# A change to a kernel

A Trainium2 kernel in raw Bass. Each change is traced through the code before it is run; then its result is given, and at the end why.

## The inputs

From the reference program:

~~~python
D_MODEL = 1024
BATCH = 1
SEQ = 512
DEPTH = 2
HEAD_DIM = 64
H_A = 8
KV_RANK = 128
H_IDX = 8
D_IDX = 64
TOPK_MAX = 256
H_B = 8
Q_BLOCK = 128
N_BUCKETS = 32
T5_MAX_DIST = 128
G_C = 8
CHUNK = 128
C_WIDTH = G_C * HEAD_DIM
G_D = 8
D_WIDTH = G_D * HEAD_DIM
CONV_W = 3
D_FF = 2816
N_EVEN = (DEPTH + 1) // 2
N_ODD = DEPTH // 2
ALPHA = (2.0 * DEPTH) ** 0.25
BETA = (8.0 * DEPTH) ** -0.25
LN_EPS = 1e-5
EVEN_WIDTHS = (H_A * HEAD_DIM, KV_RANK, H_IDX * D_IDX, D_IDX, H_IDX,
               H_B * HEAD_DIM, H_B * HEAD_DIM, H_B * HEAD_DIM, H_B)
ODD_WIDTHS = (C_WIDTH, C_WIDTH, D_WIDTH, D_WIDTH, D_WIDTH)
EVEN_PROJ = sum(EVEN_WIDTHS)
ODD_PROJ = sum(ODD_WIDTHS)
EVEN_MIX = H_A * HEAD_DIM + H_B * HEAD_DIM
ODD_MIX = C_WIDTH + D_WIDTH
DEPTH_2 = 1
CTX_LEN = 256
GRID_W = 64
ATT_HEADS = 8
ATT_KV_HEADS = 2
ATT_GROUP = ATT_HEADS // ATT_KV_HEADS
ATT_HEAD_DIM = 64
ATT_WIDTH = ATT_HEADS * ATT_HEAD_DIM
ATT_KV_WIDTH = ATT_KV_HEADS * ATT_HEAD_DIM
ROPE_THETA = 10000.0
def setup_inputs(seed=0):
    out = dict(first_inputs(seed))
    for name, value in second_inputs(seed + 1).items():
        if name != "x":
            out[name + "_2"] = value
    return out
def setup_inputs(seed=0):
    import zlib
    import numpy as np
    out = dict(_drawn_inputs(seed))
    spreads = {}
    factors = {'rel_bias': 3.224,
     'od_sgu_g': 8.0,
     'od_sgu_b': 3.558,
     'ctx_2': 6.271,
     'c_ctx_2': 2.825,
     'b_mod_2': 2.71,
     'g_norm1_2': 8.0,
     'g_q_2': 8.0,
     'g_k_2': 8.0,
     'lb_raw_2': 8.0,
     'g_hg_2': 8.0,
     'g_norm2_2': 8.0,
     'g_final_2': 2.732}
    for name, (base, spread) in spreads.items():
        noise = np.random.default_rng([zlib.crc32(name.encode()), seed]).standard_normal(out[name].shape)
        drawn = base * np.exp(spread * noise) if base else spread * noise
        out[name] = __import__('jax').numpy.asarray(drawn.astype(out[name].dtype))
    for name, factor in factors.items():
        out[name] = (out[name] * factor).astype(out[name].dtype)
    return out
~~~

## The kernel

This version passes the check below. Parts that the changes do not touch are left out, as marked.

~~~python
import math
from contextlib import ExitStack
import concourse.bass as bass
import numpy as np
from concourse import mybir
F32 = mybir.dt.float32
F32R = mybir.dt.float32r
U8 = mybir.dt.uint8
ALU = mybir.AluOpType
ACT = mybir.ActivationFunctionType
AX = mybir.AxisListType
P = 128
# ... lines 13 to 16 left out
LC = 256
HEADS, HD = 8, 64
# ... lines 19 to 36 left out
SB_Q, SB_HQ, SB_HG, SB_K, SB_V, SB_I, SB_FF, SB_FB, SB_N = 0, 4, 8, 12, 13, 14, 18, 22, 26
SB_CTX = SB_K
# ... lines 39 to 42 left out
        self.dram, self.n, self.kt, self.cols = dram, dram.shape[0], kt, kt * P
        self.before, self.next = before, None
# ... lines 45 to 50 left out
        self.sem, self.n = sem, 0
# ... lines 52 to 55 left out
def build(nc, A, out):
    with ExitStack() as ctx:
        def sem(name):
            return ctx.enter_context(nc.semaphore(name))
        place = {"at": (nc.sbuf_base + 31) // 32 * 32}
# ... lines 61 to 79 left out
        ident = keep("ident", [P, P])
        mean_of = keep("mean_of", [P, P])
        cols = keep("cols", [P, A["cols"].shape[1]])
# ... lines 83 to 85 left out
        ARENA = place["at"]
        psum = ctx.enter_context(nc.psum_tensor("psum", [P, 8 * T], F32))
        bank = [psum[:, b * T:(b + 1) * T] for b in range(8)]
        signals = ([sem(f"w_loaded{s}") for s in range(RAW)], sem("w_high"), sem("w_low"), sem("w_used"))
        W, before = {}, None
# ... lines 91 to 247 left out
        far, at = sb("far_bias", [P, HEADS], at=at)
# ... lines 249 to 431 left out
        def rows(h):
            return slice((h % 2) * HD, (h % 2) * HD + HD)
        def blk(i):
            return slice(i * P, (i + 1) * P)
        with nc.Block() as block:
# ... lines 437 to 484 left out
            def _(act):
# ... lines 486 to 501 left out
                def prob_out(i, k):
                    u = unit(i, k)
                    if k < HEADS:
                        dst = pTb[:, k % 2, 0:i + 1, :]
                        if i or k >= 2:
                            act.wait_ge(a["pv_b"], HEADS * i + k - 1)
                    else:
                        dst = pTa[:, 0:i + 1, k % 4, :]
# ... lines 510 to 549 left out
            def _(dve):
# ... lines 551 to 647 left out
                for n, (scale, v, g) in enumerate(((8, 0, "g1"), (32, 0, "g2"), (8, 1, "g1"))):
                    g0 = A["place"][g]
                    nc.vector.scalar_tensor_tensor(gmod[:, n, :], modT[:, scale:scale + KD, v], 1.0, cols[:, g0:g0 + KD],
                                                   ALU.add, ALU.mult).then_inc(a["mod_evac"], 1)
            @block.tensor
            def _(pe):
                for n, t in enumerate((EV_CKV, EV_VB, EV_VB + 1, EV_VB + 2, EV_VB + 3, EV_MISC)):
# ... lines 655 to 658 left out
                    mm.then_inc(a["turned"], 1)
# ... lines 660 to 688 left out
                def turn(i, k):
                    u = unit(i, k)
                    pe.wait_ge(a["norm"], u + 1)
                    if u >= 2:
                        pe.wait_ge(a["prob_out"], u - 1)
                    else:
                        pe.wait_ge(a["turned_out"], 6)
                    for j in range(i + 1):
                        mm = nc.tensor.transpose(bank[3 + u % 2][:, blk(j)], tl[:, u % RING, blk(j)], ident[:, :])
                    mm.then_inc(a["prob_t"], 1)
# ... lines 699 to 755 left out
        sq, at_s = sb("sq", [P, 2, T], at=scratch)
        rstd, at_s = sb("rstd", [P, T], at=at_s)
# ... lines 758 to 762 left out
        s_zsum = sem("z_summed")
        s_out = [sem(f"stored{s}") for s in range(3)]
        nm = {n: sem("norm_" + n) for n in ("off", "sq", "zsq", "mean", "mean_sq", "var", "xc", "sum", "rstd", "y", "affine", "high")}
        count = dict.fromkeys([*nm, "zsum", "tap", "conv", "silu", "hid", "hid_hi", "hid_lo", "warm"], 0)
        ff = {n: sem("ffn_" + n) for n in ("tap", "conv", "silu", "hid", "hid_hi", "hid_lo")}
        def load_table(function):
            n, e = take("warm", 1), A["place"]["eps"]
            nc.scalar.activation(warm[:, n:n + 1], cols[:, e:e + 1], function)
# ... lines 771 to 774 left out
        class Residual(Stage):
# ... lines 776 to 800 left out
            def after_chunk(self, pe, j):
                if j == 0:
                    self.under.tensor(pe)
                if j == 2 and self.gate is None:
                    pe.wait_ge(acc_free[0], self.f0[0] + 2)
                    nc.tensor.matmul(bank[6][:, :], mean_of[:, :], xT[:, 0, :], start=True, stop=True).then_inc(nm["mean"], 1)
# ... lines 807 to 814 left out
            def square(self, act, i, r):
# ... lines 816 to 819 left out
                nc.scalar.activation(tile_sq[:, r % 2, :], xT[:, i * nt + r, :], ACT.Square).then_inc(nm["sq"], 1)
# ... lines 821 to 832 left out
            def vector(self, dve):
# ... lines 834 to 841 left out
                def take_off(i, r):
                    t = i * nt + r
                    x, b = xT[:, t, :], r % 2
                    dve.wait_ge(nm["mean"], self.c["mean"] + 1)
                    dve.wait_ge(acc_free[b], i * (nt // 2) + (self.f0[b] + r // 2 + 2))
                    nc.vector.scalar_tensor_tensor(x, bank[6][:, :], -float(KD), x, ALU.mult, ALU.add).then_inc(nm["off"], 1)
                    dve.wait_ge(nm["off"], i * nt + (self.c["off"] + r + 1))
                    dve.wait_ge(s_zsum, i * nt + (self.c["zsum"] + r + 1))
                    nc.vector.tensor_tensor(zsum[:, :], zsum[:, :], x, ALU.add).then_inc(s_zsum, 1)
                def add_square(i, r):
                    dve.wait_ge(nm["sq"], i * nt + (self.c["sq"] + r + 1))
                    dve.wait_ge(nm["zsq"], i * nt + (self.c["zsq"] + r + 1))
                    nc.vector.tensor_tensor(zsq[:, :], zsq[:, :], tile_sq[:, r % 2, :], ALU.add).then_inc(nm["zsq"], 1)
# ... lines 855 to 883 left out
        def keep_clock(pe, number):
            for _ in range(number):
                nc.tensor.matmul(bank[5][:, 0:P], mean_of[:, :], ident[:, :], start=True, stop=True)
        class Norm(Part):
# ... lines 888 to 900 left out
            def tensor(self, pe):
                if self.kind == "ln":
                    keep_clock(pe, 14)
                    pe.wait_ge(s_zsum, self.zsum)
                    nc.tensor.matmul(bank[6][:, :], mean_of[:, :], zsum[:, :], start=True, stop=True).then_inc(nm["mean"], 1)
                if self.c["rstd"]:
                    pe.wait_ge(nm["rstd"], self.c["rstd"])
# ... lines 908 to 915 left out
                for t in range(KD):
                    pe.wait_ge(nm["sq"], self.at("sq", t))
                    nc.tensor.matmul(bank[7][:, 0:self.n], mean_of[:, :], sq[:, t % 2, 0:self.n],
                                     start=t == 0, stop=t == KD - 1).then_inc(nm["sum"], 1)
            def scalar(self, act):
                load_table(ACT.Ln)
                if self.source:
                    for t in range(KD):
# ... lines 924 to 926 left out
                        nc.scalar.activation(sq[:, t % 2, 0:self.n], self.x[:, t, :], ACT.Square).then_inc(nm["sq"], 1)
                e, r = A["place"]["eps"] + self.eps, rstd[:, 0:self.n]
                if self.kind == "ln":
                    act.wait_ge(nm["mean"], self.at("mean", 0))
# ... lines 931 to 936 left out
                nc.scalar.activation(r, var, ACT.Ln, bias=cols[:, e:e + 1]).then_inc(nm["rstd"], 1)
                act.wait_ge(nm["rstd"], self.at("rstd", 0))
                nc.scalar.activation(r, r, ACT.Exp, scale=-0.5).then_inc(nm["rstd"], 1)
                if self.right:
                    for t in range(KD):
                        act.wait_ge(nm["y"], self.at("y", t))
                        nc.scalar.activation(self.right[0][:, t, :], yt[:, t % 3, 0:self.n], ACT.Identity, bias=self.shift(t),
                                             scale=self.gain(t)).then_inc(nm["high"], 1)
            def centre(self, dve, t):
                if self.kind == "ln" and t < KD:
                    nc.vector.tensor_tensor(self.x[:, t, :], self.x[:, t, :], bank[6][:, :], ALU.subtract).then_inc(nm["xc"], 1)
            def vector(self, dve):
                early = 5
                if self.kind == "ln":
                    dve.wait_ge(nm["mean_sq"], self.at("mean_sq", 0))
                    dve.wait_ge(nm["sum"], self.summed())
                    nc.vector.tensor_tensor(rstd[:, :], bank[7][:, :], rstd[:, :], ALU.subtract).then_inc(nm["var"], 1)
                    for t in range(early):
                        self.centre(dve, t)
                dve.wait_ge(nm["rstd"], self.at("rstd", 1))
                for t in range(KD + 1):
# ... lines 958 to 967 left out
                    if t and self.right:
# ... lines 969 to 972 left out
                        nc.vector.tensor_tensor(self.right[1][:, v, :], full, self.right[0][:, v, :].bitcast(F32),
                                                ALU.subtract).then_inc(self.ready[0], 1)
            def gpsimd(self, pool):
                for t in range(KD):
                    pool.wait_ge(nm["y"], self.at("y", t))
                    dst = self.x[:, t, :] if self.kind == "ln" else ht[:, t % 3, 0:self.n]
# ... lines 979 to 987 left out
        class Up(Stage):
# ... lines 989 to 999 left out
            def scalar(self, act):
                load_table(ACT.Silu)
                self.first_high(act)
                def tile(i, j, ahead):
# ... lines 1004 to 1016 left out
                    if j % 2:
# ... lines 1018 to 1021 left out
                        nc.scalar.activation(hidH[:, i * 2 + j // 2, :], hid[:, :], ACT.Copy).then_inc(ff["hid_hi"], 1)
                chunks(act, self.w.n, tile)
            def vector(self, dve):
                self.first_low(dve)
                def tile(i, j, ahead):
                    b = j % 2
                    if self.taps is not None:
                        acc, y = bank[b], ab[:, b, :]
                        dve.wait_ge(ff["tap"], i * RAW + (self.c["tap"] + j + 1))
                        nc.vector.scalar_tensor_tensor(y[:, 1:T], acc[:, 0:T - 1], self.tap(i, j, 1), y[:, 1:T],
                                                       ALU.mult, ALU.add).then_inc(ff["conv"], 1)
# ... lines 1033 to 1092 left out
        c_ready, s_ctx = sem("c_ready"), sem("ctx_in")
        class ContextNorm(Norm):
# ... lines 1095 to 1097 left out
            def sync(self, sp):
                sp.dma_start(cT[:, :, :], A["cT"]).then_inc(s_ctx, 16)
# ... lines 1100 to 1108 left out
        o = {n: sem("odd_" + n) for n in ("par", "tril", "turned", "own", "square", "rstd", "gz", "tap", "mix", "full", "high")}
# ... lines 1110 to 1113 left out
        class OddMixer(Project):
# ... lines 1115 to 1120 left out
            def sync(self, sp):
                sp.wait_ge(self.w.used, self.w.c0)
                sp.dma_start(sgu_w[:, :, :], A["sgu_w"]).then_inc(o["par"], 16)
                sp.dma_start(sgu_b[:, :, :], A["sgu_b"]).then_inc(o["par"], 16)
                sp.dma_start(sgu_g[:, :], A["sgu_g"]).then_inc(o["par"], 16)
# ... lines 1126 to 1134 left out
            def tensor(self, pe):
# ... lines 1136 to 1139 left out
                for m in range(4):
# ... lines 1141 to 1143 left out
                    mm.then_inc(o["turned"], 1)
# ... lines 1145 to 1159 left out
            def scalar(self, act):
# ... lines 1161 to 1169 left out
                def high(t):
                    act.wait_ge(o["full"], 5 + t if t < 4 else t - 3)
                    nc.scalar.activation(xH[:, t, :], od_hT[:, self.result_tile(t), :], ACT.Copy).then_inc(o["high"], 1)
                for c in range(OD_N - 1):
# ... lines 1174 to 1179 left out
                    if c == 9:
                        act.wait_ge(o["own"], 8)
                        nc.scalar.activation(vst[:, 2, :], vst[:, 1, :], ACT.Ln, bias=cols[:, e:e + 1], scale=1.0 / HD)\
                            .then_inc(o["rstd"], 1)
                        act.wait_ge(o["rstd"], 1)
                        nc.scalar.activation(vst[:, 2, :], vst[:, 2, :], ACT.Exp, scale=-0.5).then_inc(o["rstd"], 1)
# ... lines 1186 to 1198 left out
            def vector(self, dve):
# ... lines 1200 to 1206 left out
                def values_in():
                    for m in range(4):
                        dve.wait_ge(o["turned"], m + 1)
# ... lines 1210 to 1212 left out
                    wait(step(nc.vector.tensor_reduce(vst[:, 0, :], groups(vtm), AX.X, ALU.add)))
# ... lines 1214 to 1219 left out
                def normalise():
                    dve.wait_ge(o["rstd"], 2)
                    wait(7)
                    nc.vector.tensor_tensor(groups(vtm), groups(vtm), per_group(2), ALU.mult).then_inc(o["own"], 1)
                    own.n += 1
                    wait(own.n)
                    dve.wait_ge(o["par"], 48)
                    assert step(nc.vector.tensor_tensor(vtm[:, :, :], vtm[:, :, :],
                                                        sgu_g[:, :].unsqueeze(1).to_broadcast([P, NB, HEADS * HD]), ALU.mult)) == self.normed
# ... lines 1229 to 1287 left out
        sb_hT, at = sb("sb_hT", [P, SB_N, T], at=ARENA)
        sb_hc, at = sb("sb_hc", [P, SB_N - SB_CTX, LC], at=at)
# ... lines 1290 to 1298 left out
        NK = LC + T
        KT = NK // P
        pT2, _ = sb("probs_t", [P, KT, 4, P], at=at)
        rope, at = sb("rope", [P, 4, T], at=at)
        nrot, at = sb("head_rot", [P, 2, T], at=at)
        nsin, at = sb("head_sin", [P, 2, T], at=at)
        turn64, at = sb("rope_turn", [P, P], at=at)
        mean64, at = sb("mean_of_head", [P, P], at=at)
        sec_par = sem("sec_par")
        class ProjectBoth(Stage):
            def sync(self, sp):
                super().sync(sp)
                for tile, dram in ((mean64, "mean64"), (turn64, "turn64"), (rope, "rope")):
                    sp.dma_start(tile[...], A[dram]).then_inc(sec_par, 16)
                sp.wait_ge(sec_par, 48)
            def tensor(self, pe):
                w = self.w
                def tile(i, j):
# ... lines 1317 to 1319 left out
                    products(pe, w, j, (cH, cL), bank[2 + j % 2][:, 0:LC]).then_inc(w.used, 1)
                self.first_chunks(pe)
                tiles(pe, SB_CTX, lambda i, j: self.chunk(pe, i, j), RAW)
                tiles(pe, w.n, tile, SB_CTX)
            def scalar(self, act):
                self.first_high(act)
                def tile(i, j, ahead, both):
                    self.finished(act, i, j)
                    if both:
                        nc.scalar.activation(sb_hc[:, i * RAW + (j - SB_CTX), :], bank[2 + j % 2][:, 0:LC], ACT.Copy)
                    self.emptied(nc.scalar.activation(sb_hT[:, i * RAW + j, :], bank[j % 2][:, :], ACT.Copy), j)
                    self.high(act, i, j, ahead)
                with act.Fori(0, SB_CTX // RAW) as i:
                    for j in range(RAW):
                        tile(i, j, True, False)
                chunks(act, self.w.n, lambda i, j, ahead: tile(i, j, ahead, True), SB_CTX)
# ... lines 1336 to 1341 left out
        kall, at = sb("keys", [P, NK], at=at)
        qst = [xH[:, 4:8, :], xL[:, 4:8, :]]
        kst, at = sb("keys_split", [P, 2, 2, NK], F32R, at=at)
        vall, at = sb("values", [P, KT, P], at=at)
        st2, at = sb("stat2", [P, 3, 32], at=at)
        nrs, _ = sb("head_rstd", [P, 6, T], at=raw_at)
        pr2, at2 = sb("probs2", [P, 4, NK], at=split_at)
        nsq, at2 = sb("head_sq", [P, 2, T], at=at2)
# ... lines 1350 to 1356 stand in the diff
        NR = NT - 1
        GATES_AT = 8
        SUMS_AT = 14
        g = {n: sem("gla_" + n) for n in (
            "lb", "inside", "sig", "fg", "k", "ln", "scan", "diff", "exp",
            "mult", "level", "pred", "since", "to_end", "qe", "kd", "kd_turned", "kd_out", "kv", "state", "ksum", "diag",
            "diag_out", "o", "sq", "mean", "rstd", "y")}
        shared = {n: b[n] for n in ("v_turned", "v_out", "o_hi", "o_lo")}
        VT, OT = 2, NB
        CTX_FF = SB_FF - SB_CTX
        def gate(u):
            return (u % 2) * HG + u // 2
        def bx(u):
            return sb_hT[:, SB_FF + gate(u), :]
        def bc(u):
            return sb_hc[:, CTX_FF + gate(u), :]
        def both(tile, d):
            return tile[:, d * HG:(d + 1) * HG, :]
        gates_x, gates_c = sb_hT[:, SB_FF:SB_FF + U7, :], sb_hc[:, CTX_FF:CTX_FF + U7, :]
        lb = Steps(g["lb"])
        def lb_step(dve, ins):
            dve.wait_ge(g["lb"], lb.mark(ins))
        def lower_bounds(dve):
            r = A["place"]["lb_raw"]
            raw0, raw1 = cols[:, r:r + U7], cols[:, r + U7:r + 2 * U7]
            lb_step(dve, nc.vector.tensor_tensor(lbs[:, 0, :], raw0, raw1, ALU.max))
# ... lines 1383 to 1389 stand in the diff
            lb_step(dve, nc.vector.tensor_scalar(lbs[:, 5, :], lbs[:, 0, :], -1.0, 1.0, ALU.mult, ALU.add))
            lb_step(dve, nc.vector.tensor_scalar(lbs[:, 0, :], lbs[:, 0, :], GATE_FLOOR, None, ALU.max))
            e = A["place"]["g_hg"]
            lb_step(dve, nc.vector.tensor_scalar(gain_hg[:, :], cols[:, e:e + 1], float(P) ** -0.5, None, ALU.mult))
        LB_STEPS = 9
        def sum_gates(dve, u):
            dve.wait_ge(g["ln"], 4)
            x, c = (bx(u), bc(u)) if u % 2 == 0 else (bx(u)[:, ::-1], bc(u)[:, ::-1])
            nc.vector.tensor_tensor_scan(x, inside[:, :], x, 0.0, ALU.mult, ALU.add).then_inc(g["scan"], 1)
            nc.vector.tensor_tensor_scan(c, c, c, 0.0, ALU.add, ALU.bypass).then_inc(g["scan"], 1)
        def head_tile(n):
            return sb_hT[:, SB_K, :] if n == 0 else sb_hc[:, SB_K - SB_CTX, :] if n == 1 else sb_hT[:, SB_Q + n - 2, :]
        def width(n):
            return LC if n == 1 else T
        def turned(v):
# ... lines 1405 to 1433 stand in the diff
        def turns(u):
            return 3 * (u // 2) + (1 if u % 2 == 0 else 3)
        def out_low(dve, i):
            dve.wait_ge(b["o_hi"], i + 1)
            nc.vector.tensor_tensor(xL[:, 0:4, blk(i)], bank[7][:, :].rearrange("p (r q) -> p r q", r=4),
                                    xH[:, 0:4, blk(i)].bitcast(F32), ALU.subtract).then_inc(b["o_lo"], 1)
        U2 = 8 * NB
        with nc.Block() as block:
# ... lines 1442 to 1448 stand in the diff
                pool.wait_ge(g["inside"], 1)
# ... lines 1450 to 1463 stand in the diff
                        for f in (bx(u), bc(u)):
                            nc.gpsimd.tensor_scalar(f, f, lbs[:, 5, t:t + 1], lbs[:, 0, t:t + 1], ALU.mult, ALU.add)\
                                .then_inc(g["fg"], 1)
                        pool.wait_ge(g["fg"], 2 * t + 2)
                        nc.gpsimd.tensor_scalar(kx[:, u, :], bx(u), -1.0, 1.0, ALU.mult, ALU.add).then_inc(g["k"], 1)
                        nc.gpsimd.tensor_scalar(kc[:, u, :], bc(u), -1.0, 1.0, ALU.mult, ALU.add).then_inc(g["k"], 1)
            @block.scalar
            def _(act):
                e = A["place"]["eps"] + 1
                for n in range(NT):
# ... lines 1474 to 1480 stand in the diff
                for n in range(NT):
                    act.wait_ge(b["rstd"], n + 1)
                    r = nrs[:, n, 0:width(n)]
# ... lines 1484 to 1494 stand in the diff
                        for t in (both(gates_x, d), both(gates_c, d)):
                            nc.scalar.activation(t, t, ACT.Ln).then_inc(g["ln"], 1)
                def prob_out(u):
                    r = u % 4
                    if u % 2 == 0 and u >= 4:
                        act.wait_ge(b["pv"], u // 2 - 1)
                    if u % 2:
                        act.wait_ge(b["prob_t"], turns(u) - 1)
                        src = bank[5][:, :].rearrange("s (r j q) -> s j r q", r=2, j=2)
                        nc.scalar.activation(pT2[:, 4:KT, r - 1:r + 1, :], src, ACT.Copy).then_inc(b["prob_out"], 1)
                    act.wait_ge(b["prob_t"], turns(u))
                    nc.scalar.activation(pT2[:, 0:4, r, :], bank[4 + u % 2 * 2][:, :].rearrange("s (j q) -> s j q", j=4),
                                         ACT.Copy).then_inc(b["prob_out"], 1)
                for u in range(U2 + HIGH + 1):
                    if OUT <= u < U2 + OUT:
                        prob_out(u - OUT)
# ... lines 1511 to 1517 stand in the diff
                            act.wait_ge(b["prob_t"], turns(u - 4))
                        nc.scalar.activation(pr2[:, u % 4, :], wide[:, logit_cols(u)], ACT.Exp, bias=st2[:, 0, u:u + 1],
                                             accum_out=st2[:, 1, u:u + 1]).then_inc(b["exp"], 1)
                    if u == U2 + OUT:
                        x = sb_hT[:, SB_HQ:SB_HG + HG, :]
                        nc.scalar.activation(x, x, ACT.Silu)
                    if u >= HIGH and (u - HIGH) % 8 == 7:
                        i = (u - HIGH) // 8
                        act.wait_ge(b["pv"], 4 * i + 4)
                        nc.scalar.activation(xH[:, 0:4, blk(i)], bank[7][:, :].rearrange("p (r q) -> p r q", r=4), ACT.Copy)\
                            .then_inc(b["o_hi"], 1)
# ... lines 1529 to 1563 stand in the diff
                        dve.wait_ge(b["exp"], v + 1)
                        nc.vector.reciprocal(st2[:, 2, v:v + 1], st2[:, 1, v:v + 1]).then_inc(b["recip"], 1)
                    if u < U2:
                        dve.wait_ge(b["logits"], u + 1)
                        nc.vector.tensor_reduce(st2[:, 0, u:u + 1], wide[:, logit_cols(u)], AX.X, ALU.max, negate=True)\
                            .then_inc(b["max"], 1)
                    if 0 <= v < U2:
                        dve.wait_ge(b["recip"], v + 1)
# ... lines 1572 to 1580 stand in the diff
                    if SUMS_AT <= u < SUMS_AT + U7:
                        sum_gates(dve, u - SUMS_AT)
                    if u >= HIGH + 1 and (u - HIGH - 1) % 8 == 7:
# ... lines 1584 to 1616 stand in the diff
                        nc.tensor.matmul(wide[:, c0 + c:c0 + c + k.stop - k.start], q, kst[:, kv, 0, k], start=True, stop=False)
                        mm = nc.tensor.matmul(wide[:, c0 + c:c0 + c + k.stop - k.start], q, kst[:, kv, 1, k], start=False, stop=True)
                    mm.then_inc(b["logits"], 1)
                def turn(u):
                    pe.wait_ge(b["norm"], u + 1)
                    if u >= 2:
                        pe.wait_ge(b["prob_out"], turns(u - u % 2 - 1))
                    for j in range(4, KT):
                        mm = nc.tensor.transpose(bank[5][:, blk(2 * (u % 2) + j - 4)], pr2[:, u % 4, blk(j)], ident[:, :])
                    if u % 2:
                        mm.then_inc(b["prob_t"], 1)
                    for j in range(4):
                        mm = nc.tensor.transpose(bank[4 + u % 2 * 2][:, blk(j)], pr2[:, u % 4, blk(j)], ident[:, :])
                    mm.then_inc(b["prob_t"], 1)
                def values(n):
                    kv, half = (n // 2) % 2, n % 2
# ... lines 1633 to 1635 left out
                    for j in range(KT):
                        mm = nc.tensor.matmul(bank[7][rows(kv), half * 2 * P:(half + 1) * 2 * P], vall[:, j, kv * HD:(kv + 1) * HD],
                                              pT2[:, j, 2 * half:2 * half + 2, :], start=j == 0, stop=j == KT - 1)
                    mm.then_inc(b["pv"], 1)
                for u in range(U2 + HIGH):
                    if u < U2:
                        logits(u)
                    if TURN <= u < U2 + TURN:
                        turn(u - TURN)
# ... lines 1645 to 1655 left out
        eb = sb_hT[:, SB_Q:SB_Q + 2, :]
        kds = (sb_hT[:, SB_Q + 2:SB_Q + 4, :].rearrange("p a t -> p (a t)")[:, 0:5 * P],
               sb_hT[:, SB_K:SB_K + 2, :].rearrange("p a t -> p (a t)")[:, 0:5 * P])
# ... lines 1659 to 1677 left out
        with nc.Block() as block:
# ... lines 1679 to 1687 left out
            def _(pool):
# ... lines 1689 to 1695 left out
                def sum_keys(hd):
                    if hd:
                        pool.wait_ge(g["diag"], hd)
                    else:
                        pool.wait_ge(shared["v_out"], VT + 2 * HG)
                    nc.gpsimd.tensor_tensor(ksum, kx[:, 2 * hd, :], kx[:, 2 * hd + 1, :], ALU.add).then_inc(g["ksum"], 1)
# ... lines 1702 to 1712 left out
                    nc.gpsimd.tensor_tensor(mk, halves(kx[:, u, :], u, l)[1], ek, ALU.mult).then_inc(g["mult"], 1)
# ... lines 1714 to 1718 left out
            def _(act):
# ... lines 1720 to 1733 left out
                def kd_out(u):
                    act.wait_ge(g["kd_turned"], u + 1)
                    if u:
                        act.wait_ge(g["kv"], u)
# ... lines 1738 to 1740 left out
                def read_out(hd, part):
                    if part == 0:
                        act.wait_ge(g["o"], hd + 1)
                        nc.scalar.activation(osq, bank[6][:, :], ACT.Square, scale=HG_SCALE).then_inc(g["sq"], 1)
                    elif part == 1:
                        act.wait_ge(g["mean"], hd + 1)
# ... lines 1747 to 1749 left out
                        nc.scalar.activation(ors, bank[7][:, :], ACT.Ln, bias=cols[:, e:e + 1]).then_inc(g["rstd"], 1)
                        act.wait_ge(g["rstd"], 2 * hd + 1)
                        nc.scalar.activation(ors, ors, ACT.Exp, scale=-0.5).then_inc(g["rstd"], 1)
                    else:
                        act.wait_ge(g["y"], 2 * hd + 2)
                        nc.scalar.activation(xH[:, 4 + hd, :], oy, ACT.Copy).then_inc(shared["o_hi"], 1)
                prepare(0)
                for hd in range(HG):
                    act.wait_ge(shared["v_turned"], VT + 2 * hd + 2)
                    nc.scalar.activation(v_tm7[:, hd, 0:NB, :], bank[3][:, :].rearrange("t (c v) -> t c v", c=NB), ACT.Copy)\
                        .then_inc(shared["v_out"], 1)
                    nc.scalar.activation(v_tm7[:, hd, NB:NB + 2, :], bank[4][:, 0:LC].rearrange("t (c v) -> t c v", c=2), ACT.Copy)\
                        .then_inc(shared["v_out"], 1)
# ... lines 1763 to 1783 left out
            def _(dve):
                def states(u):
                    dve.wait_ge(g["kv"], u + 1)
# ... lines 1787 to 1789 left out
                    nc.vector.tensor_tensor(qe[:, u % 4, :], sb_hT[:, SB_HQ + u // 2, :], eb[:, u % 2, :], ALU.mult).then_inc(g["qe"], 1)
                    S = state[:, u % 4, :, :]
                    nc.vector.tensor_copy(S[:, 0, :], bank[5][:, 0:P]).then_inc(g["state"], 1)
                    for p in range(3):
                        dve.wait_ge(g["state"], 4 * u + p + 1)
                        nc.vector.scalar_tensor_tensor(S[:, p + 1, :], S[:, p, :], eb[:, u % 2, last(u, chunk_at(u, p))],
                                                       bank[5][:, blk(p + 1)], ALU.mult, ALU.add).then_inc(g["state"], 1)
                def read_out(hd, part):
                    if part == 0:
                        dve.wait_ge(g["rstd"], 2 * hd + 2)
# ... lines 1800 to 1803 left out
                        nc.vector.tensor_tensor(oy, oy, sb_hT[:, SB_HG + hd, :], ALU.mult).then_inc(g["y"], 1)
# ... lines 1805 to 1817 left out
                for n in range(JOBS + LAG):
                    if n < JOBS:
# ... lines 1820 to 1826 left out
                        nc.vector.tensor_tensor(dk, border, k, ALU.subtract).then_inc(g["diff"], 1)
# ... lines 1828 to 1836 left out
            def _(pe):
                for hd in range(HG):
                    if hd:
                        pe.wait_ge(shared["v_out"], VT + 2 * hd)
                    for c in range(NB):
                        mm = nc.tensor.transpose(bank[3][:, blk(c)], sb_hT[:, SB_I + hd, blk(c)], ident[:, :])
                    mm.then_inc(shared["v_turned"], 1)
                    for c in range(2):
                        mm = nc.tensor.transpose(bank[4][:, blk(c)], sb_hc[:, SB_I - SB_CTX + hd, blk(c)], ident[:, :])
                    mm.then_inc(shared["v_turned"], 1)
                pe.wait_ge(shared["v_out"], VT + 2 * HG)
                def turn(u):
                    pe.wait_ge(g["kd"], u + 1)
                    if u:
                        pe.wait_ge(g["kd_out"], u)
                    for p in range(3):
                        nc.tensor.transpose(bank[3][:, blk(p)], kds[u % 2][:, blk(p)], ident[:, :])
                    for p in range(2):
                        mm = nc.tensor.transpose(bank[4][:, blk(p)], kds[u % 2][:, blk(3 + p)], ident[:, :])
                    mm.then_inc(g["kd_turned"], 1)
                def sums(u):
# ... lines 1858 to 1866 left out
                    mm.then_inc(g["kv"], 1)
                def diagonal(hd):
# ... lines 1869 to 1871 left out
                    elif hd:
                        pe.wait_ge(g["rstd"], 2 * hd - 3)
# ... lines 1874 to 1891 left out
                def mean(hd):
                    pe.wait_ge(g["sq"], hd + 1)
                    pe.wait_ge(g["diag_out"], min(hd + 2, HG))
                    nc.tensor.matmul(bank[7][:, :], mean_of[:, :], osq, start=True, stop=True).then_inc(g["mean"], 1)
# ... lines 1896 to 1933 left out
def rope_constants():
    half, axis = HD // 4, HD // 2
    turn = np.zeros((HD, HD), np.float32)
# ... lines 1937 to 1949 left out
def level_masks():
# ... lines 1951 to 2031 left out
    column("g_q", np.tile(i["g_q_2"][0], 2)[:, None])
    column("g_k", np.tile(i["g_k_2"][0], 2)[:, None])
# ... lines 2034 to 2040 left out
def kernel(**inputs):
# ... lines 2042 to 2044 left out
    arrays, place = layout({n: np.asarray(v) for n, v in inputs.items()})
    A = {n: nc.dram_tensor(f"in_{n}", v.shape, mybir.dt.from_np(v.dtype), kind="ExternalInput").ap()
# ... lines 2047 to 2052 left out
~~~

## The check

Each version is built for the chip and then run in the instruction-level simulator with its race detector on. The run must end, and the outputs must be finite and agree with the reference within bounds. A version can fail by a data race, a semaphore race, a deadlock, NaN or inf, wrong values, a read of memory that it has not written, or a refusal by the build. The simulator fills memory that was never written with NaN and refuses most reads of bytes that still belong to an earlier tile.

## Change 1, to the kernel above

~~~diff
--- before.py
+++ after.py
@@ -1350,7 +1350,7 @@
         inside, at2 = sb("gla_inside", [P, T], at=at2)
         masks_in = (sb("masks_in0", [P, LEVELS * P], at=raw_at + U7 * T * 4)[0], sb("masks_in1", [P, LEVELS * P], at=at2)[0])
         assert at2 + LEVELS * P * 4 <= split_end
-        b = {n: sem("sec_" + n) for n in ("masks", "sq", "mean", "rstd", "gain", "rot", "cos", "sin", "roped", "k_hi", "k_lo", "q_hi",
+        b = {n: sem("sec_" + n) for n in ("scaled", "sq", "mean", "rstd", "gain", "rot", "cos", "sin", "roped", "k_hi", "k_lo", "q_hi",
                                           "q_lo", "v_turned", "v_out", "logits", "max", "exp", "recip", "norm", "prob_t", "prob_out", "pv", "o_hi", "o_lo")}
         HIGH = PV + 1
         NT = 6
@@ -1383,7 +1383,7 @@
             lb_step(dve, nc.vector.tensor_tensor(lbs[:, 1, :], raw0, lbs[:, 0, :], ALU.subtract))
             lb_step(dve, nc.vector.tensor_tensor(lbs[:, 2, :], raw1, lbs[:, 0, :], ALU.subtract))
         def lower_bounds_end(dve):
-            dve.wait_ge(g["sig"], 1)
+            dve.wait_ge(g["sig"], 5)
             lb_step(dve, nc.vector.tensor_tensor(lbs[:, 3, :], lbs[:, 1, :], lbs[:, 2, :], ALU.add))
             lb_step(dve, nc.vector.reciprocal(lbs[:, 4, :], lbs[:, 3, :]))
             lb_step(dve, nc.vector.tensor_tensor(lbs[:, 0, :], lbs[:, 1, :], lbs[:, 4, :], ALU.mult))
@@ -1405,29 +1405,24 @@
             return v + 1 if v else 0
         def mean_bank(n):
             return bank[n if n < 4 else n + 2][:, 0:width(n)]
-        def keys_high(act):
-            act.wait_ge(b["gain"], 2)
-            act.wait_ge(b["roped"], 1)
+        def keys_high(act, kv):
+            act.wait_ge(b["scaled"], 2)
             for far in range(2):
-                for kv in range(2):
-                    nc.scalar.activation(kst[rows(kv ^ far), kv, 0, :], kall[rows(kv), :], ACT.Copy).then_inc(b["k_hi"], 1)
-        def keys_low(dve):
+                nc.scalar.activation(kst[rows(kv ^ far), kv, 0, :], kall[rows(kv), :], ACT.Copy).then_inc(b["k_hi"], 1)
+        def keys_low(dve, kv):
+            dve.wait_ge(b["k_hi"], 2 * kv + 1)
             for far in range(2):
-                for kv in range(2):
-                    dve.wait_ge(b["k_hi"], kv + 1)
-                    nc.vector.tensor_tensor(kst[rows(kv ^ far), kv, 1, :], kall[rows(kv), :], kst[rows(kv), kv, 0, :].bitcast(F32),
-                                            ALU.subtract).then_inc(b["k_lo"], 1)
+                nc.vector.tensor_tensor(kst[rows(kv ^ far), kv, 1, :], kall[rows(kv), :], kst[rows(kv), kv, 0, :].bitcast(F32),
+                                        ALU.subtract).then_inc(b["k_lo"], 1)
         def query_rows(kv, i):
             return sb_hT[rows(kv), SB_Q:SB_Q + 4, blk(i)]
-        def queries_high(act, i):
-            act.wait_ge(b["roped"], NR)
-            for kv in range(2):
-                nc.scalar.activation(qst[kv][rows(kv), :, blk(i)], query_rows(kv, i), ACT.Copy).then_inc(b["q_hi"], 1)
-        def queries_low(dve, i):
-            for kv in range(2):
-                dve.wait_ge(b["q_hi"], 2 * i + kv + 1)
-                nc.vector.tensor_tensor(qst[kv][rows(1 - kv), :, blk(i)], query_rows(kv, i),
-                                        qst[kv][rows(kv), :, blk(i)].bitcast(F32), ALU.subtract).then_inc(b["q_lo"], 1)
+        def queries_high(act, i, kv):
+            act.wait_ge(b["scaled"], NT)
+            nc.scalar.activation(qst[kv][rows(kv), :, blk(i)], query_rows(kv, i), ACT.Copy).then_inc(b["q_hi"], 1)
+        def queries_low(dve, i, kv):
+            dve.wait_ge(b["q_hi"], 2 * i + kv + 1)
+            nc.vector.tensor_tensor(qst[kv][rows(1 - kv), :, blk(i)], query_rows(kv, i),
+                                    qst[kv][rows(kv), :, blk(i)].bitcast(F32), ALU.subtract).then_inc(b["q_lo"], 1)
         wide = psum[:, :]
         def logit_cols(u):
             return slice((u % 2) * 1024 + 256, (u % 2) * 1024 + 1024)
@@ -1442,7 +1437,7 @@
             @block.sync
             def _(sp):
                 for d in range(2):
-                    sp.dma_start(masks_in[d][:, :], A["level_masks"][d]).then_inc(b["masks"], 16)
+                    sp.dma_start(masks_in[d][:, :], A["level_masks"][d]).then_inc(sec_par, 16)
             @block.gpsimd
             def _(pool):
                 nc.gpsimd.memset(inside[:, :], 1.0).then_inc(g["inside"], 1)
@@ -1450,14 +1445,14 @@
                 nc.gpsimd.memset(inside[:, :].rearrange("p (c t) -> p c t", c=NB)[:, :, 0:1], 0.0).then_inc(g["inside"], 1)
                 for v in range(NR):
                     n = turned(v)
-                    pool.wait_ge(b["gain"], n + 1)
+                    pool.wait_ge(b["gain"], v + 1)
                     if v >= 2:
                         pool.wait_ge(b["roped"], v - 1)
                     nc.gpsimd.tensor_tensor(nrot[:, v % 2, :], head_tile(n), rope[:, 2 if v == 0 else 0, :], ALU.mult)\
                         .then_inc(b["cos"], 1)
+                pool.wait_ge(g["sig"], 4)
                 pool.wait_ge(g["lb"], LB_STEPS)
                 for d in range(2):
-                    pool.wait_ge(g["sig"], 2 * d + 3)
                     for hd in range(HG):
                         u = 2 * hd + d
                         t = gate(u)
@@ -1474,7 +1469,9 @@
                     if n >= 2:
                         act.wait_ge(b["mean"], n - 1)
                     nc.scalar.activation(nsq[:, n % 2, 0:width(n)], head_tile(n), ACT.Square).then_inc(b["sq"], 1)
-                load_table(ACT.Ln)
+                for d in range(2):
+                    for t in (both(gates_x, d), both(gates_c, d)):
+                        nc.scalar.activation(t, t, ACT.Sigmoid).then_inc(g["sig"], 1)
                 for n in range(NT):
                     act.wait_ge(b["mean"], n + 1)
                     nc.scalar.activation(nrs[:, n, 0:width(n)], mean_bank(n), ACT.Ln, bias=cols[:, e:e + 1]).then_inc(b["rstd"], 1)
@@ -1484,11 +1481,9 @@
                     nc.scalar.activation(r, r, ACT.Exp, scale=-0.5).then_inc(b["rstd"], 1)
                 act.wait_ge(g["lb"], 3)
                 nc.scalar.activation(lbs[:, 1:3, :], lbs[:, 1:3, :], ACT.Exp).then_inc(g["sig"], 1)
-                keys_high(act)
-                for d in range(2):
-                    for t in (both(gates_x, d), both(gates_c, d)):
-                        nc.scalar.activation(t, t, ACT.Sigmoid).then_inc(g["sig"], 1)
-                queries_high(act, 0)
+                for kv in range(2):
+                    keys_high(act, kv)
+                    queries_high(act, 0, kv)
                 def gate_logs():
                     for d in range(2):
                         act.wait_ge(g["k"], 2 * HG * (d + 1))
@@ -1511,7 +1506,8 @@
                     if u == GATES_AT:
                         gate_logs()
                     if u < U2 and u % 8 == 4 and u // 8 + 1 < NB:
-                        queries_high(act, u // 8 + 1)
+                        for kv in range(2):
+                            queries_high(act, u // 8 + 1, kv)
                     if u < U2:
                         act.wait_ge(b["max"], u + 1)
                         if u >= 4:
@@ -1529,35 +1525,40 @@
             @block.vector
             def _(dve):
                 lower_bounds(dve)
+                def gain_of(n):
+                    at_g = A["place"]["g_k" if n < 2 else "g_q"]
+                    return cols[:, at_g:at_g + 1]
+                for v in range(NR):
+                    n = turned(v)
+                    dve.wait_ge(b["sq"], n + 1)
+                    nc.vector.tensor_scalar(head_tile(n), head_tile(n), gain_of(n), None, ALU.mult).then_inc(b["gain"], 1)
                 for n in range(2):
                     dve.wait_ge(b["v_turned"], n + 1)
                     c = 2 if n == 0 else 4
                     nc.vector.tensor_copy(vall[:, 0:2, :] if n == 0 else vall[:, 2:6, :],
                                           bank[4 + n][:, 0:c * P].rearrange("s (j d) -> s j d", j=c)).then_inc(b["v_out"], 1)
-                def normalise(n):
-                    at_g = A["place"]["g_k" if n < 2 else "g_q"]
-                    dst = kall[:, 0:LC] if n == 1 else head_tile(n)
-                    dve.wait_ge(b["rstd"], NT + n + 1)
-                    nc.vector.scalar_tensor_tensor(dst, head_tile(n), cols[:, at_g:at_g + 1], nrs[:, n, 0:width(n)], ALU.mult, ALU.mult)\
-                        .then_inc(b["gain"], 1)
-                def turn(v):
+                for v in range(NR):
                     dve.wait_ge(b["rot"], v + 1)
                     if v >= 2:
                         dve.wait_ge(b["roped"], v - 1)
-                    nc.vector.tensor_tensor(nsin[:, v % 2, :], bank[2 + v % 2][:, :], rope[:, 3 if v == 0 else 1, :], ALU.mult)\
+                    nc.vector.tensor_tensor(nsin[:, v % 2, :], bank[4 + v % 2][:, :], rope[:, 3 if v == 0 else 1, :], ALU.mult)\
                         .then_inc(b["sin"], 1)
                     dve.wait_ge(b["sin"], v + 1)
                     dve.wait_ge(b["cos"], v + 1)
-                    dst = kall[:, LC:NK] if v == 0 else head_tile(turned(v))
-                    nc.vector.tensor_tensor(dst, nrot[:, v % 2, :], nsin[:, v % 2, :], ALU.add).then_inc(b["roped"], 1)
+                    nc.vector.tensor_tensor(head_tile(turned(v)), nrot[:, v % 2, :], nsin[:, v % 2, :], ALU.add).then_inc(b["roped"], 1)
                 for n in range(NT):
-                    normalise(n)
-                    if n >= 2:
-                        turn(n - 2)
-                turn(NR - 1)
+                    dve.wait_ge(b["rstd"], NT + n + 1)
+                    if n == 1:
+                        nc.vector.scalar_tensor_tensor(kall[:, 0:LC], head_tile(n), gain_of(n), nrs[:, n, 0:LC], ALU.mult, ALU.mult)\
+                            .then_inc(b["scaled"], 1)
+                    else:
+                        dve.wait_ge(b["roped"], n if n else 1)
+                        nc.vector.tensor_tensor(kall[:, LC:NK] if n == 0 else head_tile(n), head_tile(n), nrs[:, n, :], ALU.mult)\
+                            .then_inc(b["scaled"], 1)
+                for kv in range(2):
+                    keys_low(dve, kv)
+                    queries_low(dve, 0, kv)
                 lower_bounds_end(dve)
-                keys_low(dve)
-                queries_low(dve, 0)
                 for u in range(U2 + HIGH + 2):
                     v = u - 2
                     if 0 <= v < U2:
@@ -1572,9 +1573,10 @@
                         t = pr2[:, v % 4, :]
                         nc.vector.tensor_scalar(t, t, st2[:, 2, v:v + 1], None, ALU.mult).then_inc(b["norm"], 1)
                     if u < U2 and u % 8 == 4 and u // 8 + 1 < NB:
-                        queries_low(dve, u // 8 + 1)
+                        for kv in range(2):
+                            queries_low(dve, u // 8 + 1, kv)
                     if u < 2:
-                        dve.wait_ge(b["masks"], 32)
+                        dve.wait_ge(sec_par, 80)
                         nc.vector.tensor_copy(level_mask[:, u, :], masks_in[u][:, :])
                     if u == SUMS_AT:
                         dve.wait_ge(g["inside"], 2)
@@ -1584,33 +1586,38 @@
                         out_low(dve, (u - HIGH - 1) // 8)
             @block.tensor
             def _(pe):
-                for s in range(2):
-                    mm = nc.tensor.transpose(bank[4][:, blk(s)], sb_hc[:, SB_V - SB_CTX, blk(s)], ident[:, :])
-                mm.then_inc(b["v_turned"], 1)
-                for s in range(4):
-                    mm = nc.tensor.transpose(bank[5][:, blk(s)], sb_hT[:, SB_V, blk(s)], ident[:, :])
-                mm.then_inc(b["v_turned"], 1)
                 for n in range(NT):
                     pe.wait_ge(b["sq"], n + 1)
                     nc.tensor.matmul(mean_bank(n), mean64[:, :], nsq[:, n % 2, 0:width(n)], start=True, stop=True)\
                         .then_inc(b["mean"], 1)
+                    if n == 1:
+                        for s in range(2):
+                            mm = nc.tensor.transpose(bank[4][:, blk(s)], sb_hc[:, SB_V - SB_CTX, blk(s)], ident[:, :])
+                        mm.then_inc(b["v_turned"], 1)
+                        for s in range(4):
+                            mm = nc.tensor.transpose(bank[5][:, blk(s)], sb_hT[:, SB_V, blk(s)], ident[:, :])
+                        mm.then_inc(b["v_turned"], 1)
                 for v in range(NR):
-                    pe.wait_ge(b["gain"], turned(v) + 1)
+                    pe.wait_ge(b["gain"], v + 1)
                     if v >= 2:
                         pe.wait_ge(b["sin"], v - 1)
                     else:
-                        pe.wait_ge(b["rstd"], 4)
-                    nc.tensor.matmul(bank[2 + v % 2][:, :], turn64[:, :], head_tile(turned(v)), start=True, stop=True)\
+                        pe.wait_ge(b["v_out"], v + 1)
+                    nc.tensor.matmul(bank[4 + v % 2][:, :], turn64[:, :], head_tile(turned(v)), start=True, stop=True)\
                         .then_inc(b["rot"], 1)
-                pe.wait_ge(b["v_out"], 2)
-                pe.wait_ge(b["k_hi"], 4)
-                pe.wait_ge(b["k_lo"], 4)
+                pe.wait_ge(b["sin"], 4)
+                for n in range(2 * NT):
+                    pe.wait_ge(b["rstd"], n + 1)
+                    keep_clock(pe, 1)
                 def logits(u):
                     i, kv, r = u // 8, (u // 4) % 2, u % 4
                     if u >= 2:
                         pe.wait_ge(b["exp"], u - 1)
-                    if u % 8 == 0:
-                        pe.wait_ge(b["q_lo"], 2 * i + 2)
+                    if i == 0 and r == 0:
+                        pe.wait_ge(b["k_hi"], 2 * kv + 2)
+                        pe.wait_ge(b["k_lo"], 2 * kv + 2)
+                    if r == 0:
+                        pe.wait_ge(b["q_lo"], 2 * i + kv + 1)
                     q = qst[kv][:, r, blk(i)]
                     c0 = (u % 2) * 1024
                     for c, k in ((256, slice(0, LC)), (512, slice(LC, NK))):
~~~

### Trace

1. The diff, in order.
- The semaphore `masks` becomes `scaled`.
- `lower_bounds_end` waits `sig` 5 instead of 1.
- `keys_high/low` and `queries_high/low` run per `kv` (kst, qst, k_hi, k_lo, q_hi, q_lo).
- The mask DMAs count on `sec_par`.
- GpSimd waits `gain` v+1, and `sig` 4 once.
- ScalarE runs the sigmoids before the Ln loop and drops a table warm-up.
- VectorE applies the gain in place first, rotates in banks 4/5, then multiplies by `nrs`, counting `scaled`.
- TensorE runs the means first, V transposes after n=1, rotations into banks 4/5, keep_clock into bank 5, and per-kv waits in `logits`.

2. `sec_par`. Does a wait mix old and new DMAs? The earlier stage has `sp.wait_ge(sec_par, 48)`, so the first three transfers have landed before the two mask DMAs are issued. `dve.wait_ge(sec_par, 80)` is 48+32, the full count of both. The Trainium skill's DMA page says only the full increment means the data has landed; 80 is that full count. Closed.

3. `sig`. ScalarE issues four sigmoids (1..4), then `Exp` on lbs (5). The Trainium skill's PSUM page calls ScalarE's queue strict FIFO, and one engine makes all the increments. GpSimd's wait for 4 covers the sigmoids; VectorE's wait for 5 covers the Exp. That Exp waits `lb` 3, which `lower_bounds` supplies as VectorE's first work. No cycle.

4. Gain in place. For v=0..4, `turned(v)` is 0,2,3,4,5. VectorE waits `sq` n+1 (1,3,4,5,6) before overwriting head_tile(n), so ScalarE's Square has read the raw tile. Can `sq` reach 6? Square n waits `mean` n-1 from n=2. TensorE's mean loop waits only `sq`, with the transposes inside it waiting for nothing. So it can. `gain` counts 1..5 in v order; the new waits `v + 1` in GpSimd and TensorE match. Tile 1 gets no gain here and is multiplied by `gain_of(1)` later.

5. Banks. `mean_bank` gives 0,1,2,3,6,7. The V transposes go to 4 and 5. VectorE copies them to vall, `v_out` 1 then 2. Rotation v=0 writes bank 4 after `v_out` 1, and v=1 writes bank 5 after `v_out` 2. v=2 (bank 4) waits `sin` 1; v=3 (bank 5) waits `sin` 2; v=4 (bank 4) waits `sin` 3. Each wait names the last reader of that bank. While rotation 0 writes bank 4, VectorE may copy bank 5: a different bank. The explicit `v_out` 2 wait before logits is gone, but v=1 already waited for it, so `vall` is complete for `values`.

6. keep_clock in bank 5. Who last read bank 5? The `nsin` product for v=3, which makes `sin` 4. `pe.wait_ge(b["sin"], 4)` stands in front. The v=4 product may still read bank 4, which keep_clock leaves alone. The loop waits `rstd` 1..12; ScalarE makes 6 Ln and 6 Exp increments, exactly 12. Logits then write banks 0,1 (u=0) and 2,3 (u=1), whose Ln reads are done. Bank 4 is next written by turn(0), after `norm` 1, which VectorE issues long after `sin` 5 and its own wait for it. The removed waits on `rstd` 4 are covered by this loop.

7. The rotation loop. For v=0: rot 1, product into nsin[0], waits on `sin` 1 and `cos` 1, then the sum into head_tile(0). Does the in-place write race with its readers? TensorE's read is finished at `rot` 1 and GpSimd's at `cos` 1; both are waited. For v=2 nsin[0] is reused after `roped` 1, and nrot[0] is reused by GpSimd after `roped` 1. For v=4 the count is `roped` 3. The slots are ordered.

8. The scaling loop. n=0 waits `rstd` 7 and `roped` 1, and writes kall[:, 256:768]. n=1 writes kall[:, 0:256] from the raw tile, gain and nrs. n=2 waits `roped` 2 (v=1), and n=5 waits `roped` 5 (v=4). `scaled` runs to 6. Is gain, rotation, then rstd the same arithmetic? The old order multiplied by gain and rstd and then rotated. The names `mean64`/"mean_of_head" and `turn64` point to a per-head rstd, constant over a head's rows, and a rotation inside a head, so the factor commutes, up to rounding. The squares still come from values before the gain.

9. Keys and queries. ScalarE waits `scaled` 2, then writes kst for kv=0, far 0 and 1 (k_hi 1,2); waits `scaled` 6 for q_hi 1; then kv=1 (k_hi 3,4) and q_hi 2. VectorE waits k_hi 1, reads kst[rows(0),0,0], and makes k_lo 1,2; waits q_hi 1 and makes q_lo 1; then k_hi 3, whose far=0 write is kst[rows(1),1,0]. Both inputs of each subtract sit on rows(kv). All six `scaled` steps precede VectorE's first k_hi wait, so no cycle forms.

10. `logits`. At u=0: k_hi 2, k_lo 2, q_lo 1. At u=4: k_hi 4, k_lo 4, q_lo 2. Both halves of kst for that kv and both row halves of qst[kv] are written, since q_lo follows q_hi. At u=8, i=1: q_lo 3; u=12: q_lo 4. At i=3, kv=1: 8. VectorE and ScalarE make block i+1 at u=8i+4, both kv in order, before the u=8i+8 use. Could ScalarE wait on TensorE in a circle there? queries_high at later i waits only `scaled` 6, already met.

11. GpSimd's gates. It waits `lb` 9, now reached after keys_low and queries_low. Could kx share bytes with nrs? The declaration of kx is left out. Even so, VectorE's nrs reads finish before q_hi 1, which VectorE waits for before the last `lb` steps, so such a write would be ordered. Gate tiles have the sigmoid done at `sig` 4. ScalarE's gate_logs at u=8 waits `k` 8 and 16; GpSimd depends there on VectorE work before its u loop, so that ends.

12. Weighing. No new buffer is made and the semaphore count is unchanged. Inputs of the new instructions are SBUF fp32 with [P,1] scalars, or one PSUM input on VectorE. The riskiest new access is keep_clock on bank 5, which `pe.wait_ge(b["sin"], 4)` closes; next is the in-place sum over head_tile, closed by `rot` and `cos`. Nothing traced leads to a failure, so the forecast is a pass, with what remains lying in left-out lines.

Verdict before the run: it passes the check (chance of passing: 87 in 100).

### Result

The version passed the check.

## Why change 1 passed

A near version failed with a data race:

~~~text
PsumBankConflict: PSUM bank conflict (core 0): PE WRITE(psum) and the earlier DVE READ(psum) both use PSUM bank 5, partitions 0-31, and nothing orders them: the earlier instruction is DVE instruction #1329 and engine PE is only synchronized with DVE instructions through #1327.
Prior Instruction I-9358 : DVE TensorTensor wait:S[sec_roped]>=2 out=[dt.float32@head_sin_3280_set+512:[[1024, 128], [1, 512]]] in=[dt.float32@psum_set+2560:[[4096, 128], [1, 512]], dt.float32@rope_3278_set+512:[[2048, 128], [1, 512]]] op=AluOpType.mult  update:S[sec_sin]++1
[cut]
~~~

From that version to this one:

~~~diff
--- before.py
+++ after.py
@@ -1606,7 +1606,8 @@
                     nc.tensor.matmul(bank[4 + v % 2][:, :], turn64[:, :], head_tile(turned(v)), start=True, stop=True)\
                         .then_inc(b["rot"], 1)
+                pe.wait_ge(b["sin"], 4)
                 for n in range(2 * NT):
                     pe.wait_ge(b["rstd"], n + 1)
-                    nc.tensor.matmul(bank[5][:, 0:P], mean64[:, :], mean64[:, :], start=True, stop=True)
+                    keep_clock(pe, 1)
                 def logits(u):
                     i, kv, r = u // 8, (u // 4) % 2, u % 4
~~~

The change moves the rotations into banks 4 and 5, and the added `keep_clock(pe, 1)` loop writes bank 5 straight after them. The easiest break is the last product that reads bank 5, the one for v=3.

TensorE's last wait in the rotation loop, at v=4, is `pe.wait_ge(b["sin"], v - 1)`, so 3. That covers the product for v=2 only. The loop's own `pe.wait_ge(b["rstd"], n + 1)` counts ScalarE increments and orders no VectorE read. `pe.wait_ge(b["sin"], 4)` closes the gap, since the v=3 product makes `sin` 4. The v=4 product, which may still run, reads bank 4.

The near version lacks that line. Its message names I-9358: `S[sec_roped]>=2` is v - 1 at v=3, and `psum_set+2560` is 5 × 512, the start of bank 5. TensorE was synchronized through #1327, likely the v=2 product, while the reader is #1329. The PE write is not named; it is likely the bank 5 matmul after the rotations. The operand change in that matmul leaves the bank as it was.

The deciding rule is in the message, one bank with nothing ordering the pair; the Trainium skill's PSUM page likewise asks for guards by bank × quadrant.

On a chip. No chip run of this version is shown, and a pass in the simulator leaves that open.

The trace in hindsight. The forecast was right. Step 6 decided it: it named bank 5, the v=3 product as its last reader, and `pe.wait_ge(b["sin"], 4)` as the closing line, which the near version's message confirms. 

Recounted and correct: `sq` waits 1, 3, 4, 5, 6; twelve `rstd` increments; 48 + 32 = 80; `q_lo` 8 at i=3, kv=1.

Step 8 took the per-head meaning of `mean64` and `turn64` from names, and step 11 had no declaration of kx. The pass settles both for this check: the reordered arithmetic stays within bounds, and no race was found over kx.

To carry over. When PSUM banks are reassigned and filler matmuls are added behind a pipelined loop, find the last reader of the filler's bank and check that the first filler is ordered behind it, as here by a wait on that reader's own semaphore. The loop's last wait may lag that reader by one trip, as it does here.
